# A change to a kernel

A Trainium2 kernel in raw Bass. Each change is traced through the code before it is run; then its result is given, and at the end why.

## The inputs

From the reference program:

~~~python
D_MODEL = 1024
BATCH = 1
SEQ = 256
DEPTH = 1
POOL_WIDTH = D_MODEL // 2
POOL_WINDOWS = (2, 4, 8, 16)
POOL_GROUPS = len(POOL_WINDOWS)
POOL_GROUP_DIM = POOL_WIDTH // POOL_GROUPS
HEAD_DIM = 64
ATTN_WIDTH = D_MODEL - POOL_WIDTH
ATTN_HEADS = ATTN_WIDTH // HEAD_DIM
MIX_WIDTH = POOL_WIDTH + ATTN_WIDTH
MOBA_BLOCK = 256
MOBA_TOPK = 3
Q_CHUNK = 128
ROPE_THETA = 10000.0
MEM_LEN = 256
XATTN_HEADS = 4
XATTN_HEAD_DIM = D_MODEL // XATTN_HEADS
D_FF = 2816
CONV_WIDTH = 3
EPS = 1e-6
GRID_W = 64
CTX_LEN = 256
N_HEADS = 6
QK_NOPE_DIM = 128
QK_ROPE_DIM = 64
V_HEAD_DIM = 128
Q_LORA_RANK = 384
KV_LORA_RANK = 256
MLA_WIDTH = N_HEADS * V_HEAD_DIM
FOURIER_GROUPS = 4
FOURIER_GROUP_DIM = 64
FOURIER_WIDTH = FOURIER_GROUPS * FOURIER_GROUP_DIM
MIX_WIDTH_2 = MLA_WIDTH + FOURIER_WIDTH
IN_PROJ_WIDTH = FOURIER_WIDTH + Q_LORA_RANK + KV_LORA_RANK + QK_ROPE_DIM
ROPE_BASE = 10000.0
Q_BLOCK = 128
N_EXPERTS = 32
TOP_K = 4
D_FF_2 = 1024
SWIGLU_LIMIT = 7.0
RMS_EPS = 1e-6
def setup_inputs(seed=0):
    out = dict(first_inputs(seed))
    for name, value in second_inputs(seed + 1).items():
        if name != "x":
            out[name + "_2"] = value
    return out
def setup_inputs(seed=0):
    import zlib
    import numpy as np
    out = dict(_drawn_inputs(seed))
    spreads = {}
    factors = {'q_norm_g': 2.785,
     'norm_xattn_g': 3.32,
     'xq_norm_g': 3.2,
     'conv_b': 4.195,
     'b_mod_2': 2.775,
     'norm_attn_pre_2': 3.139,
     'norm_attn_post_2': 3.244,
     'norm_ffn_post_2': 5.172,
     'norm_q_lat_2': 7.01,
     'norm_kv_lat_2': 5.187,
     'b_router_2': 3.148,
     'b_gate_2': 8.0,
     'b_up_2': 8.0,
     'b_down_2': 8.0}
    for name, (base, spread) in spreads.items():
        noise = np.random.default_rng([zlib.crc32(name.encode()), seed]).standard_normal(out[name].shape)
        drawn = base * np.exp(spread * noise) if base else spread * noise
        out[name] = __import__('jax').numpy.asarray(drawn.astype(out[name].dtype))
    for name, factor in factors.items():
        out[name] = (out[name] * factor).astype(out[name].dtype)
    return out
~~~

## The kernel

This version passes the check below. Parts that the changes do not touch are left out, as marked.

~~~python
import concourse.bass as bass
import numpy as np
from concourse import mybir
from contextlib import ExitStack
D, T, P = 1024, 256, 128
DC = D // P
RING = 12
TILES = 16
HEADS, HEAD = 8, 64
XHEADS, XHEAD = 4, 256
FF = 2816
FF_CHUNKS = FF // P
LHEADS, NOPE, ROPE, VDIM = 6, 128, 64, 128
QLAT, KVLAT, FOUR = 384, 256, 256
EXPERTS, TOPK = 32, 4
SLOTS = 64
PART = 4
ITEM_CHUNKS = 3 * PART
HALF = D // 2
EXTRA_MAX = T * TOPK // (SLOTS + 1)
# ... lines 21 to 114 left out
def build_program(nc, input_in, mem_in, ctx_in, front_w, gate_w, up_w, down_w, table_in,
# ... lines 116 to 119 left out
    MUL, ADD, SUB = ALU.mult, ALU.add, ALU.subtract
    stack = ExitStack()
    with stack:
# ... lines 123 to 129 left out
        H = sb("normed", [P, DC, T])
        CT = sb("context_slab", [P, DC, T])
        SQ = sb("squares", [P, DC, T])
# ... lines 133 to 136 left out
        PR = sb("probs_slab", [P, 4, 512])
        PT = sb("probs_turned_slab", [P, DC, T])
        MIX = sb("mixed_slab", [P, DC, T])
# ... lines 140 to 144 left out
        stats = sb("stats", [P, 96])
# ... lines 146 to 188 left out
        MIX2 = PR[:, :, :].rearrange("p a (b n) -> p (a b) n", n=T)
        HTOK = CT[:, :, :].rearrange("p (t a) n -> p t (a n)", t=2)
        XTOK = X[:, :, :].rearrange("p (t a) n -> p t (a n)", t=2)
        UTOK = H[:, :, :].rearrange("p (t a) n -> p t (a n)", t=2)
        flat = lambda s, i, n=2: s[:, i:i + n, :].rearrange("p a n -> p (a n)")
        mix_gain, out_gain = flat(MIX2, 4, 4), flat(HOLD, 0, 4)
        junk = [flat(MIX2, 0), flat(MIX2, 2)]
        YT = [flat(SQ, 0, 4), flat(SQ, 4, 4)]
        XS = MIX2[:, 0:4, :].rearrange("p a (b s) -> p (a b) s", s=2 * SLOTS)
        expert_act = [flat(MIX2, 4), flat(MIX2, 6)]
        gate_n, up_n = flat(MIX, 0), flat(MIX, 2)
        gate_f, up_f = gate_n, up_n
        sig_f, down_n = flat(SQ, 0), flat(SQ, 2)
        b_down = MIX[:, 7, :]
        table_e = flat(MIX, 4).rearrange("p (i e) -> p i e", i=16)
        GT, GT_last = MIX[:, 6, :], MIX[:, 7, :]
# ... lines 205 to 231 left out
        stash = [flat(s, i, DC) for s, i in ((HOLD, 0), (M, 0), (VX, 0), (KX, 0), (BIG, 0), (PT, 0),
                                             (BIG, DC), (BIG, 2 * DC))]
        late_slab = stash[3:7]
        single_slab = flat(H, 0, DC)
        mod_w = [flat(s, 0, DC) for s in (HOLD, M, KX, PT)]
        mod_sum = [[flat(BIG, 2 * DC, DC), flat(MIX, 0, DC)], [flat(MIX2, 0, DC)], [flat(BIG, 2 * DC, DC)]]
        wide_gate_n, wide_gate_f = flat(M, 0, 4), flat(M, 4, 4)
        wide_up_n, wide_up_f = flat(VX, 0, 4), flat(VX, 4, 4)
        wide_sig, wide_act = wide_gate_n, wide_gate_f
        wide_down_n = wide_up_n
        bank = [stack.enter_context(nc.psum_tensor(f"bank{i}", [P, 512], F32)) for i in range(8)]
        total = bank[0:4]
        bank_gate, bank_up, bank_down, bank_turn = bank[4:8]
        logits_of = [bank_gate[:, t * P:(t + 1) * P] for t in range(2)]
        shift_at = bank_gate[:, 2 * P:2 * P + 2]
        turned_of = [bank_up[:, t * EXPERTS:(t + 1) * EXPERTS] for t in range(2)]
        rank_of_half = [bank_up[:, (2 + t) * EXPERTS:(3 + t) * EXPERTS] for t in range(2)]
        counts_at = bank_gate[:, 288:288 + EXPERTS]
        shift_row_at = bank_up[:, 5 * EXPERTS:6 * EXPERTS]
# ... lines 251 to 289 left out
        s_root = sem("root_ready")
# ... lines 291 to 326 left out
        s_gtev = sem("weights_turned_ready")
        s_down_n = sem("down_read")
        s_comb = sem("outputs_summed")
        s_half_down = sem("last_down_half_done")
        s_half_n = sem("last_down_half_read")
        s_half_comb = sem("outputs_summed_first_half")
        s_base = sem("sum_started")
        s_final = sem("final_ready")
# ... lines 335 to 339 left out
        s_out_base = sem("out_mean_of_first_half")
        s_out_sq = sem("out_squares_summed")
        s_out_gain = sem("out_times_gain")
# ... lines 343 to 390 left out
        def _(sp):
# ... lines 392 to 521 left out
            for j in range(4):
                t, half = divmod(j, 2)
                sp.wait_ge(s_final, j + 1)
                sp.dma_start(out[t, :, half * HALF:(half + 1) * HALF],
                             UTOK[:, t, half * HALF:(half + 1) * HALF]).then_inc(s_out, 16)
# ... lines 527 to 572 left out
        def _(pe):
# ... lines 574 to 601 left out
            def sum_squares(name, of, ready):
                o = begin(name)
                for k in range(DC):
                    ready(k)
                    mm = pe.matmul(o[:, 0:T], ones[:, :], of[:, k, :], start=(k == 0), stop=(k == DC - 1))
                end(mm)
            def sum_wide(name, stage, of=SQ):
                sum_squares(name, of, lambda k: squared_pair(pe, stage, k // 2))
            def sum_added(o, of, chunks, stage):
                summed(pe, stage)
                for k in range(chunks):
                    mm = pe.matmul(o[:, 0:T], ones[:, :], of[:, k, :], start=(k == 0), stop=(k == chunks - 1))
# ... lines 614 to 819 left out
            def ff_down_matmuls(s_parity, w, first):
                for i in range(2):
                    for m in range(DC):
                        mm = pe.matmul(ff_total[m // 2][:, (m % 2) * T:(m % 2 + 1) * T],
# ... lines 824 to 826 left out
                                       skip_group_check=True)
# ... lines 828 to 832 left out
            for half in range(2):
                for k in range(DC):
                    if half == 0:
                        pe.wait_ge(s_ff_gained, k + 1)
                    mm = pe.matmul(bank[0][:, half * T:(half + 1) * T],
                                   w[:, (half * DC + k) * P:(half * DC + k + 1) * P],
                                   MIX2[:, k, :], start=(k == 0), stop=(k == DC - 1))
# ... lines 840 to 948 left out
            def latent_scores(h, t):
                at, to = slice(t * P, (t + 1) * P), score_bank[t]
# ... lines 951 to 956 left out
                for i in range(2):
                    of = slice(ROPE * i, ROPE * (i + 1))
                    pe.matmul(to[i][:, :], QR[of, h // 2, at], KR[of, :], start=False,
# ... lines 960 to 1011 left out
            def turn_rows(t):
                for half in range(2):
                    pe.wait_ge(s_xnew, 2 * t + half + 1)
                    o = begin(f"yt{2 * t + half}")
                    for c in range(4):
                        at = (4 * half + c) * P
                        mm = pe.transpose(o[:, c * P:(c + 1) * P], XTOK[:, t, at:at + P], ident)
# ... lines 1019 to 1054 left out
            def gather_half(t, half):
                to = (bank_down, bank_turn)[half]
                for c in range(4):
                    at = (4 * half + c) * P
                    mm = pe.matmul(to[:, c * P:(c + 1) * P], HTOK[:, t, at:at + P], PICK[:, t, :],
                                   start=(t == 0 and c == 0), stop=(t == 1), skip_group_check=True)
# ... lines 1061 to 1076 left out
            def sum_base():
# ... lines 1078 to 1087 left out
                for part in range(2):
                    if part:
                        pe.wait_ge(s_base, 4)
                    for t in range(2):
                        for half in range(2):
                            q = 2 * half + part
                            of = slice(32 * q, 32 * (q + 1))
                            mm = pe.matmul(total[2 * t + half][:, part * T:(part + 1) * T],
                                           gates_t[of, t * P:(t + 1) * P], b_down[of, :],
                                           start=(part == 0), stop=True, skip_group_check=True)
                            if part == 0:
                                mm.then_inc(s_base, 1)
            def gather(g, bank_read):
                pe.wait_ge(s_picked, g + 1)
                for half, to in enumerate((bank_down, bank_turn)):
# ... lines 1103 to 1118 left out
            def expert_product(to, tokens, chunks, first, turns):
                for c in chunks:
# ... lines 1121 to 1134 left out
                    for i in range(2):
                        k = 2 * c + i
                        for half in range(2):
                            mm = pe.matmul(to[half * SLOTS:(half + 1) * SLOTS, :], tokens(k),
                                           weights[:, half * D + i * HALF:half * D + (i + 1) * HALF],
                                           start=(k == 0), stop=(k == DC - 1))
                    mm.then_inc(s_chunk, 1)
            def member(m):
                return lambda k: XS[:, k, m * SLOTS:(m + 1) * SLOTS]
            def activated(b):
                def operand(k):
                    at = (2 * (k % 4) + k // 4) * SLOTS
                    return expert_act[b][:, at:at + SLOTS]
                return operand
            def turn_blocks(of, done):
                for j in range(4):
                    mm = pe.transpose(bank_turn[:, j * P:(j + 1) * P], of[:, j * P:(j + 1) * P], ident)
                mm.then_inc(done, 1)
# ... lines 1153 to 1156 left out
            def combine(done, extra=False):
                pe.wait_ge(s_down_n, done)
                pe.wait_ge(s_gtev, done)
                for t in range(2):
                    for half in range(2):
                        of = slice(half * SLOTS, (half + 1) * SLOTS)
                        mm = pe.matmul(total[2 * t + half][:, :], GT[of, t * P:(t + 1) * P],
                                       down_n[of, :], start=False, stop=True, skip_group_check=True)
                        if half == 0 and extra:
                            mm.then_inc(s_half_comb, 1)
                    mm.then_inc(s_comb, 1)
            def last_down(half, chunks):
                to = (bank_up, bank_down)[half]
                for c in chunks:
                    slot = (EXPERT_CHUNKS - PART - BESIDE + c + FIRST_SLOT) % RING
                    r = EXPERT_CHUNKS - PART - BESIDE + c
                    if half == 0:
                        pe.wait_ge(expert_here[slot - slot % 2], 16 * (r // RING + 1))
                    else:
                        pe.wait_ge(expert_here[slot - slot % 2 + 1], 16)
                    for i in range(2):
                        at = half * D + i * HALF
                        mm = pe.matmul(to[i * SLOTS:(i + 1) * SLOTS, :], activated(0)(2 * c + i),
                                       ring[:, slot, at:at + HALF], start=(c == 0), stop=(c == PART - 1))
                    if half == 1:
# ... lines 1182 to 1190 stand in the diff
                        .then_inc((s_half_comb, s_comb)[half], 1)
            def expert(e, m, turns, first, next_pair, here=None, combined=None, later=False, base=False):
                if m == 0:
                    pe.wait_ge(s_xs, here * 2)
                expert_product(bank_gate, member(m), range(4), first, turns)
                if combined is not None:
                    combine(combined)
                if base:
                    sum_base()
                pe.wait_ge(s_up_n, e)
                expert_product(bank_up, member(m), range(2), first + PART, turns)
                pe.wait_ge(s_gate_n, e + 1)
                pe.wait_ge(s_up_b, e)
                turn_blocks(gate_n, s_gate_t)
                expert_product(bank_up, member(m), range(2, 4), first + PART, turns)
# ... lines 1206 to 1211 left out
                expert_product(bank_down, activated(1 - m), range(2), first + 2 * PART, turns)
# ... lines 1213 to 1216 left out
                turn_blocks(up_n, s_up_t)
                expert_product(bank_down, activated(1 - m), range(2, 4), first + 2 * PART, turns)
                if later:
                    pe.wait_ge(s_gtev, e)
                else:
                    combine(e)
# ... lines 1223 to 1230 left out
            expert_product(bank_up, member(0), range(2), PART, None)
            pe.wait_ge(s_gate_n, 1)
            turn_blocks(gate_n, s_gate_t)
            expert_product(bank_up, member(0), range(2, 4), PART, None)
            pe.wait_ge(s_up_n, 1)
            pe.wait_ge(s_gate_b, 1)
            turn_blocks(up_n, s_up_t)
            def wide_product(banks, tokens, first, turns):
                for c in range(PART):
                    weights = in_ring(ring_turn(first + c))
                    for i in range(2):
                        k = 2 * c + i
                        for half in range(2):
                            mm = pe.matmul(banks[half][:, :], tokens(k),
                                           weights[:, half * D + i * HALF:half * D + (i + 1) * HALF],
                                           start=(k == 0), stop=(k == DC - 1))
                    mm.then_inc(s_chunk, 1)
            def turn_wide(of, banks, done):
                for j in range(DC):
                    mm = pe.transpose(banks[j // 4][:, (j % 4) * P:(j % 4 + 1) * P],
                                      of[:, j * P:(j + 1) * P], ident)
                mm.then_inc(done, 1)
# ... lines 1253 to 1256 left out
            def double_expert(e):
# ... lines 1258 to 1260 left out
                wide_product((bank_gate, bank_up), wide_tokens, first, None)
                pe.wait_ge(s_up_b, e)
                wide_product((bank_down, bank_turn), wide_tokens, first + PART, None)
                pe.wait_ge(s_gate_n, e + 1)
                turn_wide(wide_gate_n, (bank_gate, bank_up), s_gate_t)
                pe.wait_ge(s_up_n, e + 1)
                pe.wait_ge(s_ea, e)
                expert_product(bank_down, activated(1), range(4), first + 2 * PART, None)
# ... lines 1269 to 1271 left out
                turn_wide(wide_up_n, (bank_turn, bank_up), s_up_t)
                combine(e)
                gather(pair_at + 1, lambda: pe.wait_ge(s_up_b, e + 1))
            def expert_after_double(e):
# ... lines 1276 to 1278 left out
                expert_product(bank_up, member(0), range(2), first + PART, None)
                pe.wait_ge(s_gate_n, e + 1)
                turn_blocks(gate_n, s_gate_t)
                expert_product(bank_up, member(0), range(2, 4), first + PART, None)
# ... lines 1283 to 1286 left out
                turn_blocks(up_n, s_up_t)
                pe.wait_ge(s_ea, e)
                pe.wait_ge(s_up_b, e + 1)
                wide_product((bank_down, bank_turn), wide_operand, first + 2 * PART, None)
                pe.wait_ge(s_down_n, e)
                pe.wait_ge(s_gtev, e)
                for t in range(2):
                    for half in range(2):
                        mm = pe.matmul(total[2 * t + half][:, :], GT[:, t * P:(t + 1) * P],
                                       wide_down_n[:, half * HALF:(half + 1) * HALF],
                                       start=False, stop=True, skip_group_check=True)
                    mm.then_inc(s_comb, 1)
# ... lines 1299 to 1314 left out
                       g + DOUBLE // 2 + 2, None, None, True)
                expert(g * 2 + DOUBLE + 3, 0, g * 2 + DOUBLE + 1, 2 * PART + ITEM_CHUNKS - STASH, None,
                       g * 2 + DOUBLE + 6, g * 2 + DOUBLE + 2)
            expert(HELD, 1, None, chunk_of(HELD), HELD // 2 + 1, None, None, True)
            expert(HELD + 1, 0, None, chunk_of(HELD + 1), None, HELD + 4, HELD)
            with pe.Fori(HELD // 2 + 1, EXPERTS // 2 - 1) as g:
                expert(g * 2, 1, g * 2 - 1, 2 * PART - BESIDE, g + 1, None, None, True)
                expert(g * 2 + 1, 0, g * 2 - 1, 2 * PART + ITEM_CHUNKS - BESIDE, None, g * 2 + 4, g * 2)
            last = EXPERTS - 1
            expert(last - 1, 1, None, chunk_of(last - 1), last // 2 + 1, None, None, True)
            expert(last, 0, None, chunk_of(last), None, last + 3, last - 1, True)
            pe.wait_ge(s_weighted, EXPERTS)
# ... lines 1327 to 1337 stand in the diff
            with pe.If(n > 0):
                with pe.Fori(0, n) as i:
                    item = i + EXPERTS
                    pe.wait_ge(s_up_b, item)
                    gather(i + PAIRS, lambda: None)
                    pe.wait_ge(s_xs, i * 4 + 4 * PAIRS + 4)
                    pe.wait_ge(s_gtev, item)
                    expert_product(bank_gate, member(0), range(4), EXPERT_CHUNKS - BESIDE, i)
                    expert_product(bank_up, member(0), range(2), EXPERT_CHUNKS - BESIDE + PART, i)
                    pe.wait_ge(s_gate_n, item + 1)
                    turn_blocks(gate_n, s_gate_t)
                    pe.wait_ge(s_weighted, item + 1)
                    turn_weights()
                    expert_product(bank_up, member(0), range(2, 4), EXPERT_CHUNKS - BESIDE + PART, i)
                    pe.wait_ge(s_up_n, item + 1)
                    pe.wait_ge(s_gate_b, item + 1)
                    turn_blocks(up_n, s_up_t)
                    keep_warm(11, bank_up)
                    pe.wait_ge(s_ea, item + 1)
                    expert_product(bank_down, activated(0), range(4), EXPERT_CHUNKS - BESIDE + 2 * PART, i)
                    keep_warm(3, bank_up)
                    combine(item + 1, True)
            pe.wait_ge(s_gtev, n + EXPERTS)
        @block.scalar
        def _(act):
            n_act, n_sq = [0], [0]
            def step(ins):
                ins.then_inc(s_act, 1)
                n_act[0] += 1
                act.wait_ge(s_act, n_act[0])
            def squares(out_, in_):
                act.activation(out_, in_, ACT.Square).then_inc(s_sq, 1)
                n_sq[0] += 1
                act.wait_ge(s_sq, n_sq[0])
            def wide_squares(pair_ready, of=lambda j: X[:, 2 * j:2 * j + 2, :], to=SQ):
                for j in range(4):
                    pair_ready(j)
                    act.activation(to[:, 2 * j:2 * j + 2, :], of(j), ACT.Square).then_inc(s_wide_sq, 1)
            def gained_squares(ready, to, gain, done):
                for j in range(4):
                    ready(j)
                    for c in (2 * j, 2 * j + 1):
                        act.activation(to[:, c, :], X[:, c, :], ACT.Copy, scale=param(gain, c)).then_inc(done, 1)
                    act.activation(SQ[:, 2 * j:2 * j + 2, :], X[:, 2 * j:2 * j + 2, :], ACT.Square)\
# ... lines 1382 to 1391 left out
            def square_and_copy(name, sq, to, in_):
                full(act, name)
                squares(sq, in_)
                evac(act, act.activation(to, in_, ACT.Copy), name)
            def load_table(function):
                act.activation(stats[:, 80:81], eps[:, 0:1], function)
            def copy_out(name, to, in_):
                full(act, name)
                evac(act, act.activation(to, in_, ACT.Copy), name)
# ... lines 1401 to 1418 left out
            for j in range(2):
                full(act, f"pm{j}")
                for g in range(2):
                    ins = act.activation(MIX[:, 2 * j + g, :], slot_bank(f"pm{j}")[:, g * T:(g + 1) * T],
                                         ACT.Copy, scale=param("pool_scale", 2 * j + g))
                evac(act, ins, f"pm{j}")
            def exchange_halves(to, of):
                for a in range(0, P, HEAD):
                    low, high = slice(a, a + HEAD // 2), slice(a + HEAD // 2, a + HEAD)
                    act.activation(to[low, :, :], of[high, :, :], ACT.Copy, scale=-1.0)
                    ins = act.activation(to[high, :, :], of[low, :, :], ACT.Copy)
# ... lines 1430 to 1441 left out
            def exps(ranges, unit, at, in_, scale):
                act.wait_ge(s_max, unit + 1)
                for i, (a, b) in enumerate(ranges):
                    ins = act.activation(PR[:, at, a:b], in_[:, a:b], ACT.Exp,
                                         bias=stats[:, 2 * (unit % 8) + i:2 * (unit % 8) + i + 1],
                                         scale=scale,
                                         accum_out=stats[:, 32 + 2 * (unit % 8) + i:
# ... lines 1449 to 1482 left out
            def cross_exps(h):
                unit = HEADS + h
                act.wait_ge(s_max, unit + 1)
                for t in range(2):
                    at = 2 * (unit % 8) + t
                    ins = act.activation(PR[:, h, t * T:(t + 1) * T], cross_bank[h][:, t * T:(t + 1) * T],
                                         ACT.Exp, bias=stats[:, at:at + 1],
                                         scale=q_scale[:, 2 * h + t:2 * h + t + 1],
                                         accum_out=stats[:, 32 + at:33 + at])
# ... lines 1492 to 1509 left out
            gained_squares(lambda j: read(act, f"xo{j}"), MIX2, "ffn_g", s_ff_gained)
# ... lines 1511 to 1534 left out
            for f in range(4, FF_CHUNKS):
                ff_base(f, f % 4, f, False)
                ff_silu(f - 1, (f - 1) % 4)
                if f == 11:
                    act.wait_ge(s_mod_sum, 1)
                    act.activation(mod_n[0], bank[1][:, :], ACT.Copy).then_inc(s_mod_read, 1)
# ... lines 1541 to 1553 left out
            step(act.activation(KR[:, 0:T], slot_bank("xrq")[:, 0:T], ACT.Copy))
            evac(act, act.activation(QL[:, 0, :], slot_bank("xrq")[:, T:2 * T], ACT.Copy), "xrq")
# ... lines 1556 to 1609 left out
            def row_squares(of, at, half):
                return act.activation(junk[half], of, ACT.Square,
                                      accum_out=stats[:, at + half:at + half + 1])
# ... lines 1613 to 1617 left out
            def mean_base(at, base):
                step(act.activation(stats[:, base:base + 1], stats[:, at:at + 1], ACT.Identity,
                                    bias=eps[:, 0:1], scale=1.0 / D))
            def mean_root(at, base, to, done):
                act.activation(stats[:, to:to + 1], stats[:, at:at + 1], ACT.Sqrt,
                               bias=stats[:, base:base + 1], scale=1.0 / D).then_inc(done, 1)
            def row_stats(t):
                for half in range(2):
                    act.wait_ge(s_xnew, 2 * t + half + 1)
                    step(row_squares(XTOK[:, t, half * HALF:(half + 1) * HALF], 76 + 2 * t, half))
                    if half == 0:
                        mean_base(76 + 2 * t, 86 + t)
                mean_root(77 + 2 * t, 86 + t, 82 + t, s_row_root)
            def normed_rows(t):
                act.wait_ge(s_row_rstd, t + 1)
                act.activation(HTOK[:, t, :], XTOK[:, t, :], ACT.Copy,
                               scale=stats[:, 82 + t:83 + t]).then_inc(s_xhat, 1)
# ... lines 1635 to 1637 left out
            mean_root(71, 84, 74, s_mix_root)
# ... lines 1639 to 1643 left out
            mean_root(73, 85, 75, s_mix_root)
            row_stats(1)
            normed_rows(1)
            def tokens(g):
                for half, bank_of in enumerate((bank_down, bank_turn)):
# ... lines 1649 to 1657 left out
            for t in range(2):
                act.activation(top_x[:, t, 0:4], top_v[:, t, 0:4], ACT.Exp, bias=stats[:, 64 + t:65 + t],
                               scale=1.0, accum_out=stats[:, 66 + t:67 + t]).then_inc(s_gate_v, 1)
                act.wait_ge(s_gate_v, t + 1)
            def gate_and_up(item, gate_done, up_done, first=False):
# ... lines 1663 to 1665 left out
                act.activation(gate_n, bank_gate[:, :], ACT.Copy).then_inc(s_gate_n, 1)
                act.wait_ge(s_gate_f, item + 1)
                act.activation(sig_f, gate_f, ACT.Sigmoid, scale=ALPHA).then_inc(s_sig, 1)
# ... lines 1669 to 1671 left out
                act.activation(up_n, bank_up[:, :], ACT.Copy).then_inc(s_up_n, 1)
            def down(done):
                act.wait_ge(s_chunk, done)
                act.activation(down_n, bank_down[:, :], ACT.Copy).then_inc(s_down_n, 1)
# ... lines 1676 to 1680 left out
            def double_expert(e):
                act.wait_ge(s_chunk, e * ITEM_CHUNKS)
                act.activation(wide_gate_n[:, 0:HALF], bank_gate[:, :], ACT.Copy)
                act.activation(wide_gate_n[:, HALF:D], bank_up[:, :], ACT.Copy).then_inc(s_gate_n, 1)
                act.wait_ge(s_chunk, e * ITEM_CHUNKS + PART)
                act.activation(wide_up_n[:, 0:HALF], bank_down[:, :], ACT.Copy)
                act.activation(wide_up_n[:, HALF:D], bank_turn[:, :], ACT.Copy).then_inc(s_up_n, 1)
# ... lines 1688 to 1691 left out
            def expert_after_double(e):
                gate_and_up(e, e * ITEM_CHUNKS, e * ITEM_CHUNKS + PART)
                act.wait_ge(s_chunk, e * ITEM_CHUNKS + 2 * PART)
                act.activation(wide_down_n[:, 0:HALF], bank_down[:, :], ACT.Copy)
                act.activation(wide_down_n[:, HALF:D], bank_turn[:, :], ACT.Copy).then_inc(s_down_n, 1)
            gate_and_up(0, PART, 2 * PART, True)
            with act.Fori(0, DOUBLE // 2 - 1) as g:
                expert(g * 2 + 1, g + 1)
                expert(g * 2 + 2, None)
            expert(DOUBLE - 1, DOUBLE // 2)
            double_expert(DOUBLE)
            expert_after_double(DOUBLE + 1)
            with act.Fori(0, (EXPERTS - DOUBLE) // 2 - 1) as g:
# ... lines 1705 to 1714 stand in the diff
                with act.Fori(0, n) as i:
                    tokens(i + PAIRS)
                    gate_and_up(i + EXPERTS, i * ITEM_CHUNKS + EXPERT_CHUNKS + PART,
                                i * ITEM_CHUNKS + EXPERT_CHUNKS + 2 * PART)
# ... lines 1719 to 1731 stand in the diff
                mean_root(71 + 2 * t, 84 + t, 74 + t, s_root)
        @block.vector
        def _(dve):
            n_dve, n_h, n_soft, n_rot = [0], [0], [0], [0]
            def step(ins, to=s_dve, n=n_dve):
                ins.then_inc(to, 1)
                n[0] += 1
                dve.wait_ge(to, n[0])
            def normed(ins):
                step(ins, s_h, n_h)
            def scale_all(out_, in_, gain, rstd, chunks):
                for c in range(chunks):
                    ins = dve.scalar_tensor_tensor(out=out_[:, c, :], in0=in_[:, c, :],
                                                   scalar=gain(c), in1=rstd, op0=MUL, op1=MUL)
                normed(ins)
            def norm_residual(gain, rstd):
                for c in range(DC):
                    dve.scalar_tensor_tensor(out=H[:, c, :], in0=X[:, c, :], scalar=param(gain, c),
                                             in1=rstd, op0=MUL, op1=MUL).then_inc(s_wide_h, 1)
            n_add = [0]
            def add_squares(stage, j, of=SQ):
                squared_pair(dve, stage, j)
                ins = dve.tensor_tensor(of[:, 0:2, :], of[:, 0:2, :], of[:, 2 * j:2 * j + 2, :], ADD)
# ... lines 1755 to 1758 left out
            def halve(of, stage):
                n = DC // 2
                while n:
                    ins = dve.tensor_tensor(of[:, 0:n, :], of[:, 0:n, :], of[:, n:2 * n, :], ADD)
# ... lines 1763 to 1766 left out
            def add_heads(j):
                dve.tensor_tensor(SQ[:, 4 * j:4 * j + 4:2, :], SQ[:, 4 * j:4 * j + 4:2, :],
                                  SQ[:, 4 * j + 1:4 * j + 4:2, :], ADD).then_inc(s_sum, 1)
            def add_products(names, stage, between=None):
                for j, name in enumerate(names):
                    full(dve, name)
                    evac(dve, dve.tensor_tensor(X[:, 2 * j:2 * j + 2, :], pair(slot_bank(name)),
                                                X[:, 2 * j:2 * j + 2, :], ADD), name)
# ... lines 1775 to 1778 left out
            def taken(r, of):
                n = MOD_N // P
                return dve.tensor_tensor(mod[:, r * n:(r + 1) * n, :],
                                         of[:, :].rearrange("p (m v) -> p m v", v=32)[:, :, 0:2],
                                         bcast(param("b_mod", r * n, n), 2), ADD)
# ... lines 1784 to 1786 left out
            def modulate(r, k):
# ... lines 1788 to 1792 left out
                for v, to in enumerate(mod_sum[r]):
                    c = param("c", 2 * k + v)
                    if k:
                        ins = dve.scalar_tensor_tensor(out=to, in0=w, scalar=c, in1=to, op0=MUL, op1=ADD)
# ... lines 1797 to 1800 left out
            def fold(gain_at, gain, i, v, plus_one, done=None):
                m = mod[:, i * DC:(i + 1) * DC, v]
                if plus_one:
                    step(dve.scalar_tensor_tensor(out=gains[:, gain_at, :], in0=m, scalar=1.0,
                                                  in1=param(gain, 0, DC), op0=ADD, op1=MUL))
                else:
                    ins = dve.tensor_tensor(gains[:, gain_at, :], m, param(gain, 0, DC), MUL)
                    step(ins, done or s_dve, n_gains if done else n_dve)
# ... lines 1809 to 1837 left out
            for src, dst, g, w in ((U, A, 0, 1), (A, B, 1, 2), (B, A, 2, 4), (A, B, 3, 8)):
                step(dve.tensor_copy(dst[:, g:4, 0:w], src[:, g:4, 0:w]))
                step(dve.tensor_tensor(dst[:, g:4, w:T], src[:, g:4, w:T], src[:, g:4, 0:T - w], ADD))
# ... lines 1841 to 1860 left out
            def rotate(to, exchanged, cos, sin, chunks):
# ... lines 1862 to 1864 left out
                step(dve.tensor_tensor(to, to, exchanged, ADD), s_rot, n_rot)
            def cross_norm(names, of, gain):
                for name in names:
# ... lines 1868 to 1871 left out
                    for c in range(4):
                        a = of[:, 4 * j + c, :]
# ... lines 1874 to 1886 left out
            def normalise(ranges, unit, at):
                s = stats[:, 32 + 2 * (unit % 8):34 + 2 * (unit % 8)]
# ... lines 1889 to 1895 left out
            def causal_max(h):
                full(dve, f"s{h}")
                p = PR[:, h % 4, :]
                evac(dve, dve.scalar_tensor_tensor(out=p[:, 0:3 * P], in0=slot_bank(f"s{h}")[:, 0:3 * P],
                                                   scalar=HEAD ** -0.5, in1=const("causal"),
                                                   op0=MUL, op1=ADD), f"s{h}")
                dve.tensor_reduce(stats[:, 2 * h:2 * h + 1], p[:, 0:P], AX.X, ALU.max, negate=True)
                step(dve.tensor_reduce(stats[:, 2 * h + 1:2 * h + 2], p[:, P:3 * P], AX.X, ALU.max,
# ... lines 1904 to 1917 left out
            evac(dve, dve.tensor_scalar(x_mean[:, :], slot_bank("xn_sum")[:, 0:2], EPS / D, EPS * EPS,
                                        MUL, ADD), "xn_sum")
            def query_mean(j):
                name = f"xqs{j}"
                full(dve, name)
                evac(dve, dve.scalar_tensor_tensor(
                    out=pair(q_scale[:, 4 * j:4 * j + 4]), in0=pair(slot_bank(name)[:, 0:4]),
                    scalar=1.0 / XHEAD, in1=over(x_mean[:, :], 2), op0=MUL, op1=ADD), name)
# ... lines 1926 to 1934 left out
            def cross_max(h):
                at = 2 * ((HEADS + h) % 8)
                dve.wait_ge(s_cross_scored, h + 1)
                for i in range(2):
                    step(dve.tensor_reduce(stats[:, at + i:at + i + 1], cross_bank[h][:, i * T:(i + 1) * T],
                                           AX.X, ALU.max, negate=True))
                s = stats[:, at:at + 2]
# ... lines 1942 to 1955 left out
            def norm_context(j):
# ... lines 1957 to 1964 left out
                elif j == 1:
                    for c in range(DC):
                        ins = dve.tensor_scalar(CT[:, c, :], CT[:, c, :], mod[:, c, 1:2], None, ADD)
# ... lines 1968 to 1974 left out
            def ff_taps(f, b):
                dve.wait_ge(s_ff_base, f + 1)
                for half in range(2):
# ... lines 1978 to 1980 left out
                    for back, taps in ((1, "conv_w1"), (2, "conv_w0")):
                        w = par[:, bass.ds(PARAM[taps][0] + half * FF_CHUNKS + f, 1)]
                        ins = dve.scalar_tensor_tensor(out=to[:, back:T], in0=ps[:, 0:T - back],
                                                       scalar=w, in1=to[:, back:T], op0=MUL, op1=ADD)
# ... lines 1985 to 2026 left out
            for j in range(4):
                dve.tensor_tensor(X[:, 2 * j:2 * j + 2, :], pair(ff_total[j]),
                                  X[:, 2 * j:2 * j + 2, :], ADD).then_inc(s_res, 1)
# ... lines 2030 to 2045 left out
            dve.tensor_tensor(SQ[:, 0:2, :], SQ[:, 0:2, :], SQ[:, 2:4, :], ADD).then_inc(s_sum, 1)
# ... lines 2047 to 2062 left out
            def latent_max(h, t):
                for i in range(2):
# ... lines 2065 to 2067 left out
                    step(dve.tensor_reduce(stats[:, at:at + 1], score_bank[t][i][:, :], AX.X, ALU.max,
                                           negate=True))
                    step(dve.tensor_scalar(stats[:, at:at + 1], stats[:, at:at + 1],
# ... lines 2071 to 2080 left out
            for j in range(4):
                t, half = divmod(j, 2)
                full(dve, f"xt{j}")
                evac(dve, dve.tensor_copy(HTOK[:, t, half * HALF:(half + 1) * HALF],
# ... lines 2085 to 2090 left out
            def mix_gained(j):
                t, half = divmod(j, 2)
                dve.wait_ge(s_mix_sq, j + 1)
                at = slice(half * HALF, (half + 1) * HALF)
                evac(dve, dve.tensor_tensor(XTOK[:, t, at], slot_bank(f"w2o{j}")[:, :], mix_gain[:, at],
                                            MUL), f"w2o{j}")
            def rstd(at, root_done, t):
                dve.wait_ge(root_done, t + 1)
                return dve.reciprocal(stats[:, at:at + 1], stats[:, at:at + 1])
            def new_rows(t):
                step(rstd(74 + t, s_mix_root, t))
                for half in range(2):
                    at = slice(half * HALF, (half + 1) * HALF)
                    dve.scalar_tensor_tensor(out=XTOK[:, t, at], in0=XTOK[:, t, at],
                                             scalar=stats[:, 74 + t:75 + t], in1=HTOK[:, t, at],
                                             op0=MUL, op1=ADD).then_inc(s_xnew, 1)
            def rows_turned(t):
                for half in range(2):
                    name = f"yt{2 * t + half}"
                    full(dve, name)
                    evac(dve, dve.tensor_copy(YT[t][:, half * HALF:(half + 1) * HALF],
                                              slot_bank(name)[:, :]), name)
            def choose(t):
                dve.wait_ge(s_lg, t + 1)
                dve.tensor_copy(logits_e[:, t * P:(t + 1) * P], logits_of[t]).then_inc(s_lge, 1)
                if t == 1:
                    rstd(82 + t, s_row_root, t).then_inc(s_row_rstd, 1)
                    dve.wait_ge(s_row_rstd, t + 1)
                dve.wait_ge(s_lt, t + 1)
                step(dve.scalar_tensor_tensor(out=logits[:, t, :], in0=turned_of[t],
                                              scalar=stats[:, 82 + t:83 + t], in1=shift_row,
                                              op0=MUL, op1=ADD))
# ... lines 2123 to 2127 left out
                step(dve.tensor_reduce(picked[:, t, :], choice[:, t, :, :].rearrange("p k e -> p e k"),
                                       AX.X, ADD), s_choice, n_choice)
                step(dve.tensor_scalar(rank[:, t, :], picked[:, t, :], -UNPICKED, UNPICKED, MUL, ADD))
                dve.wait_ge(s_rk, t + 1)
                step(dve.tensor_tensor(rank[:, t, :], rank_of_half[t], rank[:, t, :], ADD))
            n_choice = [0]
            def pick_half(t, ranks):
                for m, rank_of in enumerate(ranks):
                    ins = dve.tensor_scalar(PICK[:, t, m * SLOTS:(m + 1) * SLOTS], iota[:, 0:SLOTS],
# ... lines 2137 to 2152 left out
            step(dve.tensor_tensor(shift_row, shift_row_at, router_b, ADD))
            rstd(82, s_row_root, 0).then_inc(s_row_rstd, 1)
# ... lines 2155 to 2163 left out
            for t in range(2):
                ins = dve.tensor_scalar(stats[:, 64 + t:65 + t], top_v[:, t, 0:1], -1.0, None, MUL)
# ... lines 2166 to 2175 left out
            bias = lambda b, e: bcast(b[:, bass.ds(e, 1), :].rearrange("p o c -> p (o c)"), SLOTS)
            def gate_side(item, e):
                dve.wait_ge(s_gate_t, item + 1)
                dve.tensor_tensor(as3(gate_f), as3(bank_turn[:, :]), bias(b_gate, e), ADD)\
# ... lines 2180 to 2182 left out
            def up_side(item, e, b):
                dve.wait_ge(s_up_t, item + 1)
                dve.tensor_tensor(as3(up_f), as3(bank_turn[:, :]), bias(b_up, e), ADD)\
# ... lines 2186 to 2190 left out
                dve.scalar_tensor_tensor(out=up_f, in0=up_f, scalar=1.0, in1=gate_f, op0=ADD, op1=MUL)\
# ... lines 2192 to 2194 left out
                dve.tensor_tensor(expert_act[b], up_f, sig_f, MUL).then_inc(s_ea, 1)
            def weights_turned(item, GT=GT):
                dve.wait_ge(s_gt, item + 1)
                dve.tensor_copy(GT, bank_gate[:, 0:T]).then_inc(s_gtev, 1)
# ... lines 2199 to 2210 left out
            def add_bias(to, banks, b, e, done):
                for half in range(2):
                    wide_bias = b[:, bass.ds(e, 1), half:DC:2].rearrange("p o c -> p (o c)")
                    ins = dve.tensor_tensor(
                        to[:, half * HALF:(half + 1) * HALF].rearrange("p (c s) -> p c s", c=4),
                        banks[half][:, :].rearrange("p (c s) -> p c s", c=4), bcast(wide_bias, P), ADD)
                ins.then_inc(done, 1)
            def double_expert(item, e):
                dve.wait_ge(s_gate_t, item + 1)
                add_bias(wide_gate_f, (bank_gate, bank_up), b_gate, e, s_gate_b)
# ... lines 2221 to 2228 left out
                add_bias(wide_up_f, (bank_turn, bank_up), b_up, e, s_up_b)
# ... lines 2230 to 2233 left out
                dve.scalar_tensor_tensor(out=wide_up_f, in0=wide_up_f, scalar=1.0, in1=wide_gate_f,
                                         op0=ADD, op1=MUL).then_inc(s_ug, 1)
# ... lines 2236 to 2238 left out
            for t in range(2):
                dve.wait_ge(s_gate_v, t + 1)
                step(dve.reciprocal(stats[:, 68 + t:69 + t], stats[:, 66 + t:67 + t]))
                step(dve.tensor_tensor(choice[:, t, :, :], choice[:, t, :, :],
                                       bcast(top_x[:, t, 0:TOPK], E), MUL))
                step(dve.tensor_reduce(gates[:, t, :], choice[:, t, :, :].rearrange("p k e -> p e k"),
                                       AX.X, ADD))
                ins = dve.tensor_scalar(gates[:, t, :], gates[:, t, :], stats[:, 68 + t:69 + t], None, MUL)
# ... lines 2247 to 2256 left out
            step(dve.tensor_tensor(order_f[:, :], order_f[:, :], const("natural"), ADD))
# ... lines 2258 to 2260 left out
            step(dve.scalar_tensor_tensor(out=counts, in0=hot[:, :], scalar=-float(SLOTS), in1=counts,
                                          op0=MUL, op1=ADD))
            step(dve.tensor_scalar(blocks_e, counts, float(SLOTS), None, ALU.is_gt))
            for b in range(2, T // SLOTS):
                step(dve.scalar_tensor_tensor(out=blocks_e, in0=counts, scalar=float(SLOTS * b),
                                              in1=blocks_e, op0=ALU.is_gt, op1=ADD))
            step(dve.memset(spare, 0.0))
            step(dve.tensor_tensor_scan(blocks_sum, blocks_e, spare, 0.0, ADD, ADD))
            step(dve.tensor_copy(n_extra[:, :], blocks_sum[:, E - 1:E]))
            step(dve.tensor_tensor(table_e, over(blocks_sum, 16), bcast(iota[:, 0:16], E), ALU.is_le))
            step(dve.tensor_reduce(extra_f, table_e, AX.X, ADD))
            step(dve.tensor_copy(extra_e[:, :], extra_f))
            step(dve.tensor_tensor(table_e, table_e, over(blocks_e, 16), MUL))
            step(dve.tensor_reduce(extra_base, table_e, AX.X, ADD))
            step(dve.scalar_tensor_tensor(out=extra_base, in0=extra_base, scalar=-1.0,
                                          in1=iota[:, 0:16], op0=MUL, op1=ADD))
            step(dve.tensor_scalar(extra_f, extra_f, big_f[:, 0:1], None, ALU.is_equal))
            step(dve.tensor_tensor(extra_base, extra_base, extra_f, ADD))
            step(dve.tensor_scalar(extra_base, extra_base, 1.0, float(SLOTS), ADD, MUL),
# ... lines 2280 to 2310 left out
                    e = dve.value_load(extra_e[0:1, bass.ds(i, 1)], min_val=0, max_val=EXPERTS - 1)
                    for t in range(2):
                        ins = dve.tensor_tensor(extra_rank[:, t:t + 1], rank[:, t, bass.ds(e, 1)],
                                                extra_base[:, bass.ds(i, 1)], SUB)
                    ins.then_inc(s_xrank, 1)
                    dve.wait_ge(s_xrank, i + 1)
                    dve.wait_ge(s_gath, i * 2 + 2 * PAIRS)
                    pick([lambda t: extra_rank[:, t:t + 1]])
                    weigh(e, lambda t: extra_rank[:, t:t + 1])
                    gate_side(item, e)
                    weights_turned(item)
                    up_side(item, e, 0)
# ... lines 2323 to 2351 stand in the diff
    def put(name, a):
        at, n = TABLE[name]
        tab[:, at:at + n] = a
    r = np.arange(P)
    causal = np.where(r[None, :] <= r[:, None], 0.0, NEG)
    put("causal", np.concatenate([causal, np.zeros((P, P)), causal], 1))
    put("ident", np.eye(P))
    put("blocks", (r[:, None] // HEAD == r[None, :] // HEAD))
    half = HEAD // 2
    t = np.arange(T, dtype=f)
    inv = (f(10000.0) ** (-np.arange(half, dtype=f) / f(half))).astype(f)
    ang = (t[None, :] * inv[r % half][:, None]).astype(f)
# ... lines 2364 to 2366 left out
    put("iota", np.tile(np.arange(SLOTS), 2))
    put("before", (r[:, None] < r[None, :]))
    natural = np.array(ORDER + [0] * (PLACES - EXPERTS))
    put("slots", np.arange(2 * SLOTS))
# ... lines 2371 to 2397 left out
def lay_out(i):
# ... lines 2399 to 2410 left out
    both = lambda n: up[:, n].reshape(-1, P, P)
# ... lines 2412 to 2420 left out
    tiles += [stationary(w_in2[:, kv0:kv0 + KVLAT]),
# ... lines 2422 to 2427 left out
              np.zeros((13, P, P), f), moving(a["w_out_2"][0][:, 0:HALF]), moving(a["w_out_2"][0][:, HALF:])]
    front = np.concatenate(tiles).reshape(FRONT, TILES, P, P).transpose(0, 2, 1, 3)
    def experts(w):
        return w[0].reshape(EXPERTS, PART // 2, 2, 2, P, 2, HALF).transpose(0, 1, 4, 2, 5, 3, 6)\
# ... lines 2432 to 2436 left out
        at, n = PARAM[name]
# ... lines 2438 to 2455 left out
        at = 64 * (g % 2)
# ... lines 2457 to 2487 left out
~~~

## The check

Each version is built for the chip and then run in the instruction-level simulator with its race detector on. The run must end, and the outputs must be finite and agree with the reference within bounds. A version can fail by a data race, a semaphore race, a deadlock, NaN or inf, wrong values, a read of memory that it has not written, or a refusal by the build. The simulator fills memory that was never written with NaN and refuses most reads of bytes that still belong to an earlier tile. The race detector takes semaphore waits and drains, with what follows from them, as order. Queue order serves between TensorE's matmuls and transposes, except in the row-tile case below; on another engine it does not order a compute instruction's write after an earlier compute instruction's read, whatever the distance. It also counts as data races, when nothing orders them, two engines on one PSUM bank and 32-partition quadrant, reads included; two matmuls from different row tiles of one tiling mode into one bank and quadrant; and two Pool instructions in which different Q7 cores both read or both write the same 16 partitions, the cores being counted from each operand's start partition. A wait on an engine's compute instruction covers its earlier compute instructions. Most reads of SBUF or PSUM bytes last written under another tensor's name are refused, padding included.

## Change 1, to the kernel above

~~~diff
--- before.py
+++ after.py
@@ -1182,9 +1182,18 @@
                         mm.then_inc(s_chunk, 1)
                     elif c == PART - 1:
                         mm.then_inc(s_half_down, 1)
+            def combine_half(done, half):
+                pe.wait_ge(s_down_n, done)
+                pe.wait_ge(s_gtev, done)
+                of = slice(half * SLOTS, (half + 1) * SLOTS)
+                for t in range(2):
+                    mm = pe.matmul(total[2 * t + half][:, :], GT[of, t * P:(t + 1) * P],
+                                   down_n[of, :], start=False, stop=True, skip_group_check=True)
+                    if half == 1:
+                        mm.then_inc(s_comb, 1)
             def last_combine(half):
-                of = (down_n, gate_n)[half]
-                pe.wait_ge((s_down_n, s_half_n)[half], (EXPERTS, 1)[half])
+                of = (gate_n, up_n)[half]
+                pe.wait_ge(s_half_n, half + 1)
                 for t in range(2):
                     pe.matmul(total[2 * t + half][:, :], GT_last[:, t * P:(t + 1) * P], of,
                               start=False, stop=True, skip_group_check=True)\
@@ -1327,11 +1336,13 @@
             turn_weights()
             pe.wait_ge(s_ea, EXPERTS)
             last_down(0, range(2))
-            combine(EXPERTS - 1)
+            combine_half(EXPERTS - 1, 0)
             last_down(0, range(2, 4))
-            last_down(1, range(4))
+            last_down(1, range(2))
             pe.wait_ge(s_gtev, EXPERTS)
             last_combine(0)
+            last_down(1, range(2, 4))
+            combine_half(EXPERTS - 1, 1)
             last_combine(1)
             pe.wait_ge(s_router, 3)
             n = pe.value_load(n_extra[0:1, 0:1], min_val=0, max_val=EXTRA_MAX)
@@ -1705,10 +1716,10 @@
                 expert(g * 2 + DOUBLE + 2, g + DOUBLE // 2 + 2)
                 expert(g * 2 + DOUBLE + 3, None)
             act.wait_ge(s_half_down, 1)
-            act.activation(down_n, bank_up[:, :], ACT.Copy).then_inc(s_down_n, 1)
+            act.activation(gate_n, bank_up[:, :], ACT.Copy).then_inc(s_half_n, 1)
             load_table(ACT.Sqrt)
             act.wait_ge(s_chunk, EXPERT_CHUNKS)
-            act.activation(gate_n, bank_down[:, :], ACT.Copy).then_inc(s_half_n, 1)
+            act.activation(up_n, bank_down[:, :], ACT.Copy).then_inc(s_half_n, 1)
             act.wait_ge(s_router, 3)
             n = act.value_load(n_extra[0:1, 0:1], min_val=0, max_val=EXTRA_MAX)
             with act.If(n > 0):
@@ -1719,13 +1730,12 @@
                     down(i * ITEM_CHUNKS + EXPERT_CHUNKS + ITEM_CHUNKS)
                 load_table(ACT.Sqrt)
             def out_squares(t, half):
-                act.activation(sig_f, total[2 * t + half][:, :], ACT.Square,
+                act.activation(flat(MIX2, 0), total[2 * t + half][:, :], ACT.Square,
                                accum_out=stats[:, 70 + 2 * t + half:71 + 2 * t + half]).then_inc(s_out_sq, 1)
-                act.wait_ge(s_out_sq, 2 * half + t + 1)
+                act.wait_ge(s_out_sq, 2 * t + half + 1)
             for t in range(2):
                 act.wait_ge(s_half_comb, n * 2 + (1 + t))
                 out_squares(t, 0)
-            for t in range(2):
                 act.wait_ge(s_comb, n * 2 + (2 * EXPERTS - 1 + t))
                 out_squares(t, 1)
                 act.wait_ge(s_out_base, t + 1)
@@ -2323,29 +2333,34 @@
             dve.wait_ge(s_in["out_gain"], 16)
             def out_gained(t, half):
                 at = slice(half * HALF, (half + 1) * HALF)
-                dve.wait_ge(s_out_sq, 2 * half + t + 1)
+                if half == 0:
+                    dve.wait_ge(s_half_comb, n * 2 + (1 + t))
+                else:
+                    dve.wait_ge(s_comb, n * 2 + (2 * EXPERTS - 1 + t))
                 dve.tensor_tensor(UTOK[:, t, at], total[2 * t + half][:, :], out_gain[:, at],
                                   MUL).then_inc(s_out_gain, 1)
                 dve.wait_ge(s_out_gain, 2 * half + t + 1)
             def mean_base(t):
-                dve.wait_ge(s_out_sq, t + 1)
+                dve.wait_ge(s_out_sq, 2 * t + 1)
                 dve.tensor_scalar(stats[:, 84 + t:85 + t], stats[:, 70 + 2 * t:71 + 2 * t], 1.0 / D, EPS,
                                   MUL, ADD).then_inc(s_out_base, 1)
-            def final(t):
-                step(rstd(74 + t, s_root, t))
-                for half in range(2):
-                    at = slice(half * HALF, (half + 1) * HALF)
-                    dve.scalar_tensor_tensor(out=UTOK[:, t, at], in0=UTOK[:, t, at],
-                                             scalar=stats[:, 74 + t:75 + t], in1=XTOK[:, t, at],
-                                             op0=MUL, op1=ADD).then_inc(s_final, 1)
+            def final(t, half):
+                if half == 0:
+                    step(rstd(74 + t, s_root, t))
+                at = slice(half * HALF, (half + 1) * HALF)
+                dve.scalar_tensor_tensor(out=UTOK[:, t, at], in0=UTOK[:, t, at],
+                                         scalar=stats[:, 74 + t:75 + t], in1=XTOK[:, t, at],
+                                         op0=MUL, op1=ADD).then_inc(s_final, 1)
             out_gained(0, 0)
+            out_gained(1, 0)
             mean_base(0)
-            out_gained(1, 0)
+            out_gained(0, 1)
+            out_gained(1, 1)
+            final(0, 0)
             mean_base(1)
-            out_gained(0, 1)
-            final(0)
-            out_gained(1, 1)
-            final(1)
+            final(0, 1)
+            final(1, 0)
+            final(1, 1)
 def constants():
     f = np.float32
     tab = np.zeros((P, TABLE_N), f)
~~~

### Trace

1. The diff, hunk by hunk.
 - PE: `combine_half(done, half)` is added. It reads `GT` and one 64-partition half of `down_n`, and writes `total[half]` and `total[2 + half]`; half 1 increments `s_comb`. `last_combine` now takes `gate_n`/`up_n` and waits `s_half_n` at 1 and 2.
 - PE tail: the whole `combine(EXPERTS - 1)` becomes two halves, and `last_down(1, ...)` is cut in two around `last_combine(0)`.
 - ACT: the last down halves go to `gate_n` and `up_n`, both incrementing `s_half_n`. One increment of `s_down_n` disappears.
 - ACT tail: the squares go to `flat(MIX2, 0)`, the loops over t are merged, and the `s_out_sq` numbering changes.
 - DVE tail: `out_gained` waits `s_half_comb`/`s_comb` in place of `s_out_sq`; `mean_base` waits on a new number; `final` is split by half and the calls are reordered.

2. PE counts with no extra items. `combine(done)` added 2 to `s_comb`; `combine_half(31, 1)` adds 2, for t = 0 and 1. The combines up to `done` = 31 therefore bring `s_comb` to 62, and `last_combine(1)` brings it to 63 and 64. The tail waits are `2 * EXPERTS - 1 + t` = 63 and 64. `last_combine(0)` gives `s_half_comb` 1 and 2, matching `1 + t`. Half 0 of the combine needs no increment, because `last_combine(0)` follows it on the PE queue into the same banks and MATMULs complete in program order. These counts close.

3. Does the new home of the last down rows overwrite live data? `gate_n` is `flat(MIX, 0)`, also `gate_f`; `up_n` is `flat(MIX, 2)`, also `up_f`. DVE reads them for the last activation, whose final product increments `s_ea`. PE waits `s_ea` at `EXPERTS` before `last_down(0, ...)`, and ACT writes `gate_n` only after `s_half_down`, incremented by that product. The write of `up_n` comes after the last `s_chunk`. `down_n` is `flat(SQ, 2)` and is no longer overwritten at that point, so `combine_half(31, 1)` still reads item 30's rows. Closed by `pe.wait_ge(s_ea, EXPERTS)`.

4. Does splitting `last_down(1, ...)` break accumulation? Chunks 0 and 1 issue k-steps with `start=(c == 0)`, then `last_combine(0)` writes `total[0]` and `total[2]`, then chunks 2 and 3 continue in `bank_down`. The interposed matmuls are in other banks, so the written-bits of `bank_down` are untouched. `last_combine(0)` waits `s_half_n >= 1`, fed by `bank_up` after `s_half_down`, which `last_down(0, range(2, 4))` has already raised. No cycle. `last_combine(1)` waits `s_half_n >= 2`, fed after `s_chunk` reaches `EXPERT_CHUNKS`; all four chunks have been issued by then. Closed.

5. The extra-item path. Before, the last `down_n` copy brought `s_down_n` to 32, and an extra item's `combine(item + 1, True)` waits for 33 at i = 0. Now the last copy does not count there: item 30 leaves 31, and `down(...)` of the first extra item brings 32. With `n > 0`, PE would wait at 33 and never get it, since ACT's next `down` needs chunks that PE has not issued. With `n == 0` the block is skipped. `n_extra` counts 64-slot blocks beyond the first, after `hot` takes `SLOTS` off one expert's count, which the double expert serves. Whether the input leaves any such expert is not settled by the lines printed; the dedicated double expert points towards zero. This is a conditional fault.

6. ACT tail numbering. The order is (0,0), (0,1), (1,0), (1,1), and `2 * t + half + 1` gives 1, 2, 3, 4. `mean_base` on DVE waits 1 and 3, matching the two half-0 squares. `flat(MIX2, 0)` overlaps `XS`, last read by PE expert products that precede the final combines on PE; the wait on `s_half_comb` covers those reads. Successive squares are separated by ACT's wait on `s_out_sq`. Closed.

7. DVE numbering. The `out_gained` calls (0,0), (1,0), (0,1), (1,1) wait 1, 2, 3, 4 by `2 * half + t + 1`. `final` runs (0,0), (0,1), (1,0), (1,1), matching the store's j = 2t + half. `final(0, 0)` needs `s_root` 1, for which ACT needs `s_out_base` 1, given by the earlier `mean_base(0)`. For t = 1, `mean_base(1)` needs only `s_out_sq` 3 and precedes `final(1, 0)`. No cycle.

8. The moved PSUM reads. Are ACT's and DVE's reads of one bank still ordered? With n = 0, t = 0, half = 0: ACT runs `act.wait_ge(s_half_comb, n * 2 + (1 + t))`, that is 1, then `act.activation(flat(MIX2, 0), total[2 * t + half][:, :], ACT.Square, ...)`, reading `total[0]` over 128 partitions. DVE runs `dve.wait_ge(s_half_comb, n * 2 + (1 + t))`, also 1, then `dve.tensor_tensor(UTOK[:, t, at], total[2 * t + half][:, :], ...)`, reading the same `total[0]`. Both are released by the same matmul increment.

9. Could another wait order them? The removed line `dve.wait_ge(s_out_sq, 2 * half + t + 1)` made DVE follow ACT's square of that very bank. DVE's first wait on `s_out_sq` is now in `mean_base(0)`, after `out_gained(0, 0)` and `out_gained(1, 0)`. On the other side, ACT first waits for DVE's `s_out_base` after `out_squares(0, 1)`, so nothing holds its read of `total[0]` behind `out_gained(0, 0)`. The DVE waits ahead of the tail, such as `s_in["out_gain"]`, concern a load and not ACT's square, which comes after the last combine. The pair is unordered in both directions.

10. Two reads do not make this harmless. The Trainium skill's page on PSUM, the Partial Sum Buffer, states that ScalarE and VectorE reading one bank and quadrant together raise a collision, reads against reads included, and that the readers mostly get wrong data. The check counts it as a data race. `total[0]` is bank 0, and all four quadrants are shared.

11. The other banks. For `total[1]`, ACT waits `s_comb` 63 and so does `out_gained(0, 1)`; DVE has by then waited only `s_out_sq` 1 through `mean_base(0)`, while ACT's square of that bank is number 2. The same fault appears there.

12. Ranking. With no extra items the tail is reached and the ACT/DVE pair on bank 0 is unordered on every schedule, a race the detector reports. With extra items PE would stall first at `s_down_n` 33, a hang. The race needs only the normal path; the hang depends on an input count the printed lines do not fix. The forecast is a data race on the PSUM bank `total[0]`, between `out_squares(0, 0)` and `out_gained(0, 0)`.

Verdict before the run: it fails with a data race (chance of passing: 3 in 100).

### Result

The version failed with a data race.

~~~text
PsumBankConflict: PSUM bank conflict (core 0): Activation READ(bank0) and the earlier DVE READ(bank0) both use PSUM bank 0, partitions 0-31, and nothing orders them: the earlier instruction is DVE instruction #879 and engine Activation is only synchronized with DVE instructions through #878.
Prior Instruction I-8186 : DVE TensorTensor wait:S[outputs_summed_first_half]>=R[DVE_tmp_8183] out=[dt.float32@normed_set:[[2048, 128], [1, 512]]] in=[dt.float32@bank0_set:[[512, 128], [1, 512]], dt.float32@held_slab_set:[[2048, 128], [1, 512]]] op=AluOpType.mult  update:S[out_times_gain]++1
Current Instruction I-6223 : ACT Activation wait:S[outputs_summed_first_half]>=R[Activation_tmp_6220] out=[dt.float32@probs_slab_set:[[2048, 128], [1, 512]], dt.float32@stats_set+70:[[96, 128], [1, 1]]] in=[dt.float32@bank0_set:[[512, 128], [1, 512]], 0, 1, 0] func=ActivationFunctionType.Square  update:S[out_squares_summed]++1
~~~

## Trying a fix

Steps 8 and 9 found it: DVE #879, I-8186, is `out_gained(0, 0)`, ACT I-6223 is `out_squares(0, 0)`, both on bank0. Each bank's DVE read needs ACT's square first, with calls following ACT's order. Step 5's `s_down_n` count of 33 is mended too.

~~~diff
--- before.py
+++ after.py
@@ -1156,5 +1156,5 @@
                 mm.then_inc(s_gt, 1)
             def combine(done, extra=False):
-                pe.wait_ge(s_down_n, done)
+                pe.wait_ge(s_down_n, done - 1 if extra else done)
                 pe.wait_ge(s_gtev, done)
                 for t in range(2):
@@ -2334,11 +2334,8 @@
             def out_gained(t, half):
                 at = slice(half * HALF, (half + 1) * HALF)
-                if half == 0:
-                    dve.wait_ge(s_half_comb, n * 2 + (1 + t))
-                else:
-                    dve.wait_ge(s_comb, n * 2 + (2 * EXPERTS - 1 + t))
+                dve.wait_ge(s_out_sq, 2 * t + half + 1)
                 dve.tensor_tensor(UTOK[:, t, at], total[2 * t + half][:, :], out_gain[:, at],
                                   MUL).then_inc(s_out_gain, 1)
-                dve.wait_ge(s_out_gain, 2 * half + t + 1)
+                dve.wait_ge(s_out_gain, 2 * t + half + 1)
             def mean_base(t):
                 dve.wait_ge(s_out_sq, 2 * t + 1)
@@ -2353,11 +2350,11 @@
                                          op0=MUL, op1=ADD).then_inc(s_final, 1)
             out_gained(0, 0)
-            out_gained(1, 0)
             mean_base(0)
             out_gained(0, 1)
-            out_gained(1, 1)
             final(0, 0)
+            out_gained(1, 0)
             mean_base(1)
             final(0, 1)
+            out_gained(1, 1)
             final(1, 0)
             final(1, 1)
~~~

Squares count 1 to 4 in the order (0,0), (0,1), (1,0), (1,1), and each product now waits for its own bank's square. `s_out_gain` follows the same order. `mean_base(0)` precedes every wait for square 3, so ACT's wait on `s_out_base` closes no cycle. The split combine and split `final` stay. A hidden fault could sit in the reuse of `flat(MIX2, 0)` or `gate_n`, though the printed waits cover both. Chance of passing: 88 in 100.

The patched version passed the check.

The pass confirms the order on the four banks: each DVE product follows ACT's square, and no wait closes a cycle; the patched version was not run on a chip. The patch cures the fault, but takes back the direct DVE waits on `s_half_comb` and `s_comb`, so `out_gained(1, 0)` no longer runs ahead of the squares. The try says that each bank's DVE read needs ACT's square first; the rule asks only for an order, and either direction would do. On `total[2]` change 1 already had the opposite order, which the patch turns round. The `done - 1` edit matters only when `n` is above 0, so the passing run did not exercise it.

## Why change 1 failed

The deciding rule is the check's: two engines on one PSUM bank and quadrant need an order between them, reads included. The Trainium skill's PSUM page measures the same collision, and the readers mostly get wrong data. So a chip would be harmed whenever the two reads overlap.

Before the change, the removed `dve.wait_ge(s_out_sq, 2 * half + t + 1)` put each DVE product behind ACT's square of the same bank.

The trace in hindsight. Steps 8 and 9 decided it, and they hold.

Step 11 stops at `total[1]`. `total[3]` was unordered too, since DVE had waited only for `s_out_sq` 1. `total[2]` was ordered, because ACT waits for `s_out_base` 1, which follows `out_gained(1, 0)`.

Step 5's open question about the input is answered by the failing run: with `n` above 0, `s_half_comb` would stop at 2, short of the 3 that the tail then waits for, so reaching both reads implies `n` = 0. Its stall was real for other inputs: `combine(item + 1, True)` waits for `s_down_n` at 33, while ACT's first extra `down` brings 32. The patched version waits for 32 there, on a path that this input does not take.

To carry over. When a change replaces a wait on another engine's reader with a wait on the common producer, check each PSUM bank and quadrant that ScalarE and VectorE both read for an order, in either direction, between the two reads; one producer's increment releases both.
